# Two transformer layers: attention, retention and pooling mixers, dense and expert FFNs

A Trainium2 kernel in Tile, and a series of changes to it. Each change is traced through the code, then its result is given.

`run` goes through setup, a mixer, a dense feed-forward part, a second mixer and `experts`, each with pools of its own beside shared ones. Weights stream through `wload` by DMA into ring slots; `split` cuts them into high and low F32R parts on ScalarE and VectorE, and TensorE sums three products in PSUM; in `up`, the weights of a position without a 128-slot block are not split. In `experts` each entry of `RUNS` passes through `up`, `down` and `combine`, while `gather` for the next run is issued between the chunks of `up`. A block of fewer than 128 slots keeps inputs and activations in one `few` tile, a 128-slot block uses `xh`, `xl` and `ma2` tiles of tag `acts`, and tokens over capacity go through a `For_i` loop. Data dependencies and slot hand-over order the engines: a tile gets its slot at its first write and returns it after its last reader.

## The inputs

The reference program's inputs, by name, type and shape:

~~~text
x: float32 [1, 256, 1024]
c: float32 [1, 1024]
ctx: float32 [1, 256, 1024]
c_ctx: float32 [1024]
w_mod: float32 [2, 1024, 6144]
b_mod: float32 [2, 6144]
norm_pre_mix: float32 [2, 1024]
norm_post_mix: float32 [2, 1024]
norm_pre_ffn: float32 [2, 1024]
norm_post_ffn: float32 [2, 1024]
w_in: float32 [2, 1024, 2048]
w_out: float32 [2, 1024, 1024]
q_norm: float32 [2, 64]
k_norm: float32 [2, 64]
ret_decay_logit: float32 [2, 2, 4]
pool_w: float32 [2, 4, 64, 64]
pool_scale: float32 [2, 256]
ffn_w1: float32 [1, 1024, 2816]
ffn_w3: float32 [1, 1024, 2816]
ffn_w2: float32 [1, 2816, 1024]
moe_router: float32 [1, 1024, 8]
moe_w1: float32 [1, 8, 1024, 2816]
moe_w3: float32 [1, 8, 1024, 2816]
moe_w2: float32 [1, 8, 2816, 1024]
~~~

## The kernel

This version passes the check below. Parts that the changes do not touch are left out, as marked.

~~~python
import math
from contextlib import ExitStack
from itertools import chain
import numpy as np
import concourse.bass as bass
import concourse.tile as tile
from concourse import mybir
F32 = mybir.dt.float32
F32R = mybir.dt.float32r
I32 = mybir.dt.int32
AF = mybir.ActivationFunctionType
OP = mybir.AluOpType
DVE, ACT, PE = mybir.EngineType.DVE, mybir.EngineType.Activation, mybir.EngineType.PE
AX = mybir.AxisListType
PSUM = bass.MemoryType.PSUM
DRAM = bass.MemoryType.DRAM
D = 1024
KB = 8
SEQ = 256
FF = 2816
FB = 22
NE = 8
EPS = 1e-6
WINDOWS = (2, 4, 8, 16)
SLOTS = (64, 160, 128, 128, 64, 64, 64, 64)
RUNS = ((0,), (2,), (4,), (3,), (5,), (1, 6), (7,))
SCRATCH = 4096
RING2, RING3 = 3, 6
MA = 3
NFILL, SPL, FILLS = 2, 4, (1, 1)
SPIN0, SPIN1, SPIN2 = 15, 5, 2
C_ID, C_TRI, C_IOTA, C_I8, C_CAP, C_COS, C_SIN, C_END = np.cumsum([0, 128, 128, 256, 8, 8, 128, 128]).tolist()
def shape_constants():
    c = np.zeros((128, C_END), np.float32)
    c[:, C_ID:C_ID + 128] = np.eye(128)
    c[:, C_TRI:C_TRI + 128] = np.triu(np.ones((128, 128)), 1)
    c[:, C_IOTA:C_IOTA + 256] = np.arange(256)
    c[:, C_I8:C_I8 + 8] = np.arange(8)
    c[:, C_CAP:C_CAP + 8] = SLOTS
    n = 16
    inv = (np.float32(10000.0) ** (-np.arange(n, dtype=np.float32) / n)).astype(np.float32)
    t = np.arange(SEQ)
    pos = np.stack([t // 64, t % 64], 1).astype(np.float32)
    ang = (pos[:, :, None] * inv).astype(np.float32).astype(np.float64)
    cos = np.stack([np.cos(ang), np.cos(ang)], 2).reshape(2, 128, 64)
    sin = np.stack([-np.sin(ang), np.sin(ang)], 2).reshape(2, 128, 64)
    for i in range(2):
        c[:, C_COS + 64 * i:C_COS + 64 * i + 64] = cos[i]
        c[:, C_SIN + 64 * i:C_SIN + 64 * i + 64] = sin[i]
    dist = (np.arange(384)[None, :] - 128 - np.arange(128)[:, None]).astype(np.float32)
    pool = np.zeros((4, SEQ, SEQ))
    for g, w in enumerate(WINDOWS):
        lo = np.clip(t - w // 2, 0, SEQ)
        hi = np.clip(t + w // 2, 0, SEQ)
        m = t[:, None]
        pool[g] = ((m >= lo) & (m < hi)) / (hi - lo) - (m == t)
    pool = pool.reshape(4, 2, 128, SEQ).transpose(2, 1, 0, 3).reshape(128, 2 * 4 * SEQ)
    return c, dist, np.ascontiguousarray(pool.astype(np.float32))
def finish(steps):
    for _ in steps:
        pass
def weave(main, side, ratio):
    due = 0.0
    for _ in main:
        due += ratio
        while due >= 1:
            due -= 1
            next(side, None)
class Net:
    def __init__(self, tc, I, out, dbg=None):
        self.tc, self.nc, self.I, self.out, self.dbg = tc, tc.nc, I, out, dbg or {}
    def dump(self, name, ap):
        if name in self.dbg:
            self.nc.gpsimd.dma_start(self.dbg[name], ap)
    def latest(self, *engines):
        done = self.nc.cur_bb.bb.instructions
        return [next(i for i in reversed(done) if i.engine == e) for e in engines]
    def behind(self, instructions):
        es = ExitStack()
        for i in instructions:
            es.enter_context(self.tc.issue_after(i))
        return es
    def mm(self):
        return self.ps.tile([128, 512], F32, name="mm", tag="mm", bufs=4)
    def at(self):
        return self.ps.tile([128, 512], F32, name="at", tag="at", bufs=self.nat)
    def md(self):
        return self.ps.tile([128, 512], F32, name="md", tag="md", bufs=1)
    def four(self):
        return [self.at(), self.at(), self.at(), self.md()]
    def s4(self, shape, name, dt=F32):
        return self.tmp.tile(shape, dt, name=name, tag="s4", bufs=5)
    def s2(self, shape, name, dt=F32):
        return self.tmp.tile(shape, dt, name=name, tag="s2", bufs=5)
    def junk(self):
        return self.tmp.tile([128, D], F32, name="junk", tag="junk", bufs=1)
    def features(self):
        return [self.tmp.tile([128, KB, 512], F32R, name=i, tag=i, bufs=1) for i in ("hh", "hl")]
    def rsqrt(self, y, x, pool, scale=1.0):
        v = self.nc.vector
        w = x.shape[-1]
        t = pool.tile([128, w], F32, name="rsq_t", tag="rsq_t", bufs=4)
        q = pool.tile([128, w], F32, name="rsq_q", tag="rsq_q", bufs=4)
        v.tensor_scalar(y.bitcast(I32), x.bitcast(I32), -0.5, float(0x5F3759DF), op0=OP.mult, op1=OP.add)
        v.tensor_mul(t, y, y)
        v.scalar_tensor_tensor(t, t, -3 / 16 * scale, x, op0=OP.mult, op1=OP.mult)
        v.scalar_tensor_tensor(y, t, 9 / 16 * scale, y, op0=OP.add, op1=OP.mult)
        v.tensor_mul(t, y, y)
        v.scalar_tensor_tensor(t, t, 64 / 9 / scale ** 2, x, op0=OP.mult, op1=OP.mult)
        v.scalar_tensor_tensor(q, t, -10 / 3, t, op0=OP.add, op1=OP.mult)
        v.scalar_tensor_tensor(y, q, 5.0, y, op0=OP.add, op1=OP.mult)
    def split(self, hi, lo, x):
        self.nc.scalar.activation(hi, x, AF.Copy)
        self.nc.vector.tensor_sub(lo, x, hi.bitcast(F32))
    def wload(self, src, a, n):
        r = self.rings[self.turn % len(self.rings)]
        self.turn += 1
        t = r.tile([128, 2048], F32, name="w", tag="w")
        self.nc.sync.dma_start(t, src)
        return t.rearrange("p (a n) -> p a n", a=a)
    def wsplit(self, x, place=None):
        a, n = x.shape[1], x.shape[2]
        if place is None:
            self.hturn += 1
            p = self.hls[self.hturn % len(self.hls)]
            place = [p.tile([128, 1024], F32R, name=i, tag=i) for i in ("wh", "wl")]
        h, l = place
        hv = h.rearrange("p (a n) -> p a n", a=a)
        lv = l.rearrange("p (a n) -> p a n", a=a)
        self.split(hv, lv, x)
        return hv, lv
    def block(self, src, n, k):
        return self.wload(src[k * n // 2048], 2048 // n, n)
    def units(self, src, n, back=False, pace=0, ahead=None, place=lambda k: None, order=None):
        a = 2048 // n
        for k in order or range(0, KB, a):
            w = ahead or self.block(src, n, k)
            ahead = None
            js = list(range(0, a, a // 2))
            if back and k + a == KB:
                js.reverse()
            for j in js:
                yield k + j, a // 2, self.wsplit(w[:, j:j + a // 2], place(k + j))
            self.fill(pace)
    def product(self, units, outs, op, tail):
        units = iter(units)
        total = KB
        done, held = 0, []
        first = True
        for k0, nk, w in units:
            if len(held) == 0 and total - done > tail * nk:
                for k in range(nk):
                    for t in outs:
                        op(outs[t], t, k0 + k, w[0][:, k], w[1][:, k], first, False)
                    first = False
                yield
# ... lines 157 to 159 left out
        n = sum(h[1] for h in held)
        for t in outs:
            i = 0
            for k0, nk, w in held:
                for k in range(nk):
                    i += 1
                    op(outs[t], t, k0 + k, w[0][:, k], w[1][:, k], first and i == 1, i == n)
            yield
    def mm3(self, out, a, b, start, stop):
        mm = self.nc.tensor.matmul
        mm(out, lhsT=a[0], rhs=b[0], start=start, stop=False)
        mm(out, lhsT=a[0], rhs=b[1], start=False, stop=False)
        mm(out, lhsT=a[1], rhs=b[0], start=False, stop=stop)
    def spin(self, p, n, w):
        for _ in range(n):
            self.nc.tensor.matmul(p[:, :w], lhsT=self.ident, rhs=self.cst[:, :w], start=True, stop=True)
    def setup(self):
        nc, tc, I = self.nc, self.tc, self.I
        k = self.const
        def con(shape, name, dt=F32):
            return k.tile(shape, dt, name=name)
        tmp_ = tc.tile_pool(name="tmp", bufs=1, reuse_waits="tile")
        tmp = tmp_.__enter__()
        cvec = tmp.tile([16, 128], F32, name="cvec")
# ... lines 184 to 190 left out
        rows = tmp.tile([52, 128], F32, name="rows")
# ... lines 192 to 202 left out
        cs = tmp.tile([16, 128], F32, name="cs")
# ... lines 204 to 226 left out
        self.gscr = self.scr.tile([2, 2, 2, D], F32, name="gscr")
    def decays(self):
        nc, I = self.nc, self.I
        con = lambda shape, name: self.const.tile(shape, F32, name=name)
# ... lines 231 to 233 left out
        na, u, s, s2, r_ = (tmp.tile([128, 16], F32, name=f"dec{i}", bufs=1) for i in range(5))
# ... lines 235 to 252 left out
    def source(self, i):
        src = self.I["x"] if i < 2 else self.I["ctx"]
        return src[(i % 2) * 128:(i % 2) * 128 + 128]
    def mod_group(self, l, g, ms=(), split=0):
        nc, I = self.nc, self.I
        tile_ = lambda name: self.tmp.tile([128, 512], F32, name=name, tag="mod", bufs=2)
# ... lines 259 to 302 left out
        def col(i, j0):
            dst = self.modc[l][i]
            nc.vector.tensor_copy(dst.rearrange("p m (j f) -> p f j m", j=2), tv[:, :, j0:j0 + 2, 0:2])
        def scale(i, gain):
            s = self.modc[l][i]
            f = self.fcol[:, gain:gain + 8]
            for m in range(2):
                nc.vector.scalar_tensor_tensor(s[:, m], s[:, m], 1.0, f, op0=OP.add, op1=OP.mult)
# ... lines 311 to 325 left out
    def fill(self, n=1):
        for _ in range(n):
            next(self.filler, None)
    def gate_tile(self, l, g, m):
        t = self.s4([128, D], "gate")
        s = self.gscr[l, g, m]
        self.nc.gpsimd.dma_start(t, bass.AP(tensor=s.tensor, offset=s.offset, ap=[[0, 128], [1, D]]))
        return t
    def rstd(self, src, junk, n=D):
        nc = self.nc
        w = len(src)
        ss = self.small.tile([128, w, 2], F32, name="ss", tag="ss", bufs=6)
        for i, pieces in enumerate(src):
            for j, x in enumerate(pieces):
                nc.scalar.activation(junk[i][:, :x.shape[-1]], x, AF.Square, accum_out=ss[:, i, j:j + 1])
        return self.scale(ss if len(src[0]) == 2 else ss[:, :, 0:1], n)
    def scale(self, ss, n, r=None):
        nc = self.nc
        w = ss.shape[1]
        ms = self.small.tile([128, w], F32, name="ms", tag="ms", bufs=6)
        if ss.shape[2] == 2:
            nc.vector.scalar_tensor_tensor(ms, ss[:, :, 0], n * EPS, ss[:, :, 1], op0=OP.add, op1=OP.add)
        else:
            nc.vector.tensor_scalar(ms, ss[:, :, 0], n * EPS, None, op0=OP.add)
        if r is None:
            r = self.small.tile([128, w], F32, name="rstd", tag="rstd", bufs=6)
        self.rsqrt(r, ms, self.small, n ** 0.5)
        return r
    def begin(self, xin, hh, hl, wq):
        nc, v = self.nc, self.nc.vector
        A, B = self.modc[0][:2]
# ... lines 357 to 362 left out
        for q in range(4):
# ... lines 364 to 385 left out
            for b, t in enumerate(tr):
# ... lines 387 to 391 left out
                for m in range(2):
# ... lines 393 to 395 left out
                    else:
                        v.tensor_scalar(h[:, c], t[:, c], A[:, m, k:k + 1], B[:, m, k:k + 1], op0=OP.mult, op1=OP.add)
                self.split(hh[:, k], hl[:, k], h)
            yield
    def table_tiles(self):
        T = lambda name, *shape: self.tmp.tile([128, *shape], F32, name=name)
        return ([T(f"gain{l}", 2, 64) for l in range(2)],
                [T(f"rope{l}", 2, 2, 2, 64) for l in range(2)],
                [T(name, 384) for name in ("dist", "rf", "rb")])
    def tables(self):
# ... lines 406 to 418 left out
        for gain, rope in zip(self.gain, self.rope):
            v.tensor_scalar(gain[:, 0], gain[:, 0], 0.125, None, op0=OP.mult)
            for i in range(2):
                for t in range(2):
# ... lines 423 to 425 left out
                    for h in range(2):
                        v.tensor_mul(r5[:, :, h], sinv[:, t, :, h], g5[:, :, 1 - h])
        v.tensor_scalar(rf, dist, 0.0, None, op0=OP.max)
        v.tensor_scalar(rb, dist, -1.0, 0.0, op0=OP.mult, op1=OP.max)
    def prenorm(self, l, which, m, hh, hl):
        nc = self.nc
        A, B = self.modc[l][which], self.modc[l][which + 1]
# ... lines 433 to 438 left out
        for k0 in range(0, KB, 2):
# ... lines 440 to 446 left out
            for k in range(2):
# ... lines 448 to 450 left out
                else:
                    nc.vector.tensor_scalar(h[:, k], p[:, 256 * k:256 * k + 256], a, b, op0=OP.mult, op1=OP.add)
            self.split(hh[:, k0:k0 + 2, c], hl[:, k0:k0 + 2, c], h)
    def postnorm(self, l, which, tiles, src, g):
        nc = self.nc
# ... lines 456 to 467 left out
    def mixer(self, l, pool, xin=None):
# ... lines 469 to 471 left out
        QT = (0, 1, 2, 3) if need else (0, 1)
        QN = 128 * len(QT)
        rate = 2 if need else 1
        hh, hl = self.features() if need else self.fh
        s4, s2 = self.s4, self.s2
        sl = lambda shape, name, dt=F32: pool.tile(shape, dt, name=name, tag="sl", bufs=4)
# ... lines 478 to 481 left out
        ahead = self.tc.tile_pool(name=f"early{l}", bufs=1, side="right", reuse_waits="tile")
        early = ahead.__enter__()
        def tok(cols, n, tiles, evac, ahead=None, tail=1):
            out = {t: self.mm() for t in tiles}
            def op(o, t, k, wh, wl, start, stop):
                s = slice(t * 128, t * 128 + 128)
                self.mm3(o[:, :n], (hh[:, k, s], hl[:, k, s]), (wh, wl), start, stop)
            yield from self.product(self.units(I["w_in"][l, cols // 256:(cols + n) // 256], n, pace=rate * 512 // n, ahead=ahead), out, op, tail)
            for t in tiles:
                evac(t, out[t])
        qk = {}
        def ev_q(t, p):
            if t not in qk:
                qk[t] = sl([128, 10, 64], "qk")
            nc.scalar.activation(qk[t][:, 0:8].rearrange("p h d -> p (h d)"), p, AF.Copy)
        vt = pool.tile([128, 4, 128], F32, name="vt")
        def ev_kv(t, p):
            if t not in qk:
                qk[t] = sl([128, 10, 64], "qk")
            nc.scalar.activation(qk[t][:, 8:10].rearrange("p h d -> p (h d)"), p[:, 0:128], AF.Copy)
            nc.scalar.activation(vt[:, t], p[:, 128:256], AF.Copy)
        qT = early.tile([128, 8, QN], F32R, name="qT")
        kT = early.tile([128, 2, 2, 512], F32R, name="kT")
        def prep(t):
# ... lines 506 to 510 left out
            ss = self.small.tile([128, 10], F32, name="qss", tag="qss")
            v.tensor_reduce(ss[:, :nh], sq[:, :nh], axis=AX.X, op=OP.add)
            v.tensor_scalar(ss[:, :nh], ss[:, :nh], 1.0 / 64, EPS, op0=OP.mult, op1=OP.add)
            r = self.small.tile([128, 10], F32, name="qr", tag="qr")
# ... lines 515 to 579 left out
        mha, mla = (pool.tile([128, 4, QN], F32R, name=f"mixa{i}") for i in range(2))
        def attend():
# ... lines 582 to 584 left out
            for pr in range(4):
                kv = pr // 2
                pT = {}
                for h in (2 * pr, 2 * pr + 1):
# ... lines 589 to 591 left out
                    for t in QT:
# ... lines 593 to 598 left out
                        mx = self.small.tile([128, 1], F32, name="mx", tag="mx", bufs=4)
                        v.tensor_reduce(mx, sp[:, :n], axis=AX.X, op=OP.max, negate=True)
                        sm = self.small.tile([128, 1], F32, name="sm", tag="sm", bufs=4)
# ... lines 602 to 626 left out
            def op_qk(o, b, k, wh, wl, start, stop):
                n = QN if b < 2 else 512
                s = slice(b * 128, b * 128 + 128)
                self.mm3(o[:, :n], (wh[:, s], wl[:, s]), (hh[:, k, :n], hl[:, k, :n]), start, stop)
# ... lines 631 to 649 left out
        sg = sl([128, len(QT), 256], "sg")
        pp = sl([128, len(QT), 256], "pp")
        def ev_gp(t, p):
            nc.scalar.activation(sg[:, t], p[:, 0:256], AF.Copy)
            v.tensor_copy(pp[:, t], p[:, 256:512])
        def values():
            yield from tok(1280, 256, (0, 1, 2, 3), lambda t, p: nc.scalar.activation(rv[:, t], p[:, :256], AF.Copy))
            r3 = rv.rearrange("p t (h d) -> p (t h) d", d=64)
            mu = self.small.tile([128, 16], F32, name="mu", tag="mu", bufs=1)
            v.tensor_reduce(mu, r3, axis=AX.X, op=OP.add)
            v.tensor_scalar(mu, mu, 1.0 / 64, None, op0=OP.mult)
            v.tensor_tensor(r3, r3, mu[:, :, None].to_broadcast([128, 16, 64]), op=OP.subtract)
        def pool_tokens():
            band, ys = [], []
            for m in range(2):
                t = pool.tile([128, 4, 256], F32, name="band", tag="band", bufs=2)
                nc.sync.dma_start(t, I["band"][:, m * 1024:(m + 1) * 1024].rearrange("p (g t) -> p g t", g=4))
                band.append(t)
            wp = pool.tile([128, 2, 128], F32, name="wp")
# ... lines 669 to 690 left out
            mp.extend(pool.tile([128, 2, QN], F32R, name="mp", tag="band", bufs=2) for _ in range(2))
# ... lines 692 to 700 left out
        if need:
            res = self.es.enter_context(self.tc.tile_pool(name="res", bufs=1, side="right", reuse_waits="tile"))
            self.res_t = [res.tile([128, D], F32, name=f"res{i}") for i in range(2)]
            self.ctx_pool = self.tc.tile_pool(name="resc", bufs=1, side="right", reuse_waits="tile")
            res = self.ctx_pool.__enter__()
            self.res_t += [res.tile([128, D], F32, name=f"res{i}") for i in (2, 3)]
            for i in range(4):
                nc.gpsimd.dma_start(self.res_t[i], self.source(i))
        else:
            self.ctx_pool.__exit__(None, None, None)
            more = self.es.enter_context(self.tc.tile_pool(name="ring2", bufs=RING2, side="right", reuse_waits="tile"))
            self.rings = [self.ring] * 4 + [more] * RING2
            self.route = self.es.enter_context(self.tc.tile_pool(name="route", bufs=1, side="right", reuse_waits="tile"))
            self.router()
        def mixed(k, s):
            return (mha[:, k, s], mla[:, k, s]) if k < 4 else [t[:, k % 2, s] for t in (mr if k < 6 else mp)]
# ... lines 717 to 731 left out
        def retain():
            ro = sl([128, len(QT), 4, 64], "ro")
            pair = []
            for hd in range(4):
# ... lines 736 to 739 left out
                def win(d):
                    return bass.AP(tensor=d.tensor, offset=d.offset, ap=[list(d.ap[0]), [128, 2], [1, 256]])
                def scores(r, kt, q0, d):
                    sp = self.at()
                    for i, t in enumerate((kt + 1, kt)):
                        s = slice(t * 128, t * 128 + 128)
                        for j, q in enumerate((ret["qd"], ret["qz"])):
                            nc.tensor.matmul(sp[:, i * 256:i * 256 + 256], lhsT=ret["kp"][:, hd, s], rhs=q[:, hd, q0:q0 + 256],
                                             start=j == 0, stop=j == 1)
                    v.tensor_tensor(r, sp.rearrange("p (a q) -> p a q", a=2), win(d), op=OP.mult)
# ... lines 750 to 759 left out
                if hd % 2:
                    op = self.at()
                    for side in range(len(sides)):
                        n = len(sides[side])
                        for b in range(n):
                            for i, (h, x) in enumerate(pair):
# ... lines 766 to 777 left out
        def normed(p, ro, b):
            nq = len(QT)
            nt = nq * 2
            x = p[:, :QN].rearrange("p (t h d) -> p t h d", h=2, d=64)
# ... lines 782 to 784 left out
            var = self.small.tile([128, 8], F32, name="var", tag="var")
            v.tensor_reduce(var[:, :nt].rearrange("p (t h) -> p t h", h=2), sq[:, :nq], axis=AX.X, op=OP.add)
            v.tensor_scalar(var[:, :nt], var[:, :nt], 1.0 / 64, EPS, op0=OP.mult, op1=OP.add)
            rr = self.small.tile([128, 8], F32, name="rr", tag="rr")
# ... lines 789 to 800 left out
        order = (2, 3, 0, 1) if need else QT
        outs = {(t, i): self.mm() for t in order for i in range(1 if need else 2)}
        def op_out(o, to, k, wh, wl, start, stop):
            t, i = to
            s = slice(t * 128, t * 128 + 128)
            c = slice(0, 512) if need else slice(i * 512, i * 512 + 512)
            self.mm3(o, mixed(k, s), (wh[:, c], wl[:, c]), start, stop)
        w = I["w_out"][l]
        if need:
            side = self.product(self.units(w[0:2], 512, back=True, pace=1), outs, op_out, 1)
        else:
            side = self.product(self.units(w, 1024, pace=1, order=(0, 2, 6, 4)), outs, op_out, 2)
        weave(retain(), side, 0.75 if need else 1.5)
        finish(side)
        if need:
            more = {(t, 1): o for t, o in zip(order, self.four())}
            outs.update(more)
            u = self.units(w[2:4], 512, pace=1,
                           place=lambda k: [sl([128, 1024], "wx", F32R) for _ in range(2)] if k >= 4 else None)
            finish(self.product(u, more, op_out, 4))
        g = {}
        if need:
            post = lambda t: self.postnorm(l, 0, (t,), [[outs[t, 0], outs[t, 1]]], g)
            for t in order[:2]:
                post(t)
            self.rest = lambda: [post(t) for t in order[2:]]
        else:
            self.logits([[outs[t, 0], outs[t, 1]] for t in order])
    def router(self):
        nc, v = self.nc, self.nc.vector
        A, B = self.modc[1][2], self.modc[1][3]
        early = lambda shape, name: self.route.tile(shape, F32, name=name)
# ... lines 833 to 848 left out
    def product_router(self, src):
        nc = self.nc
        xT = self.tmp.tile([128, KB, 256], F32, name="xT", tag="hh", bufs=1)
# ... lines 852 to 870 left out
    def logits0(self):
        self.l0 = self.small.tile([128, 2, NE], F32, name="l0", bufs=1)
        self.nc.vector.tensor_copy(self.l0, self.product_router(self.res_t))
    def logits(self, outs):
        nc, v = self.nc, self.nc.vector
        res, l0 = self.res_t[:2], self.l0
        gate = self.gate_tile(1, 0, 0)
        pn = [self.s4([128, D], "pn") for _ in outs]
        halves = [(t, half, slice(half * 512, half * 512 + 512)) for t in range(2) for half in range(2)]
        ss = self.small.tile([128, 2, 2], F32, name="ss", tag="ss", bufs=6)
        for t, half, c in halves:
            nc.scalar.activation(self.junk()[:, :512], outs[t][half], AF.Square, accum_out=ss[:, t, half:half + 1])
            v.tensor_mul(pn[t][:, c], outs[t][half], gate[:, c])
        r = self.scale(ss, D)
        f = self.product_router(pn)
        ss = self.small.tile([128, 2, 2], F32, name="ss", tag="ss", bufs=6)
# ... lines 887 to 892 left out
        for t in range(2):
            v.scalar_tensor_tensor(self.lgt[:, t], l0[:, t], self.rs[:, t:t + 1], self.bias, op0=OP.mult, op1=OP.add)
    def up(self, h, hh, hl, c):
        o, (wh, wl) = h
        for k in range(KB):
            self.mm3(o[:, c], (wh[:, k], wl[:, k]), (hh[:, k, c], hl[:, k, c]), k == 0, k == KB - 1)
    def dense(self, pool):
        nc, I = self.nc, self.I
        v = nc.vector
        hh, hl = self.features()
        acc = [pool.tile([128, D], F32, name=f"acc{t}") for t in range(4)]
        fb = 0
        for part, nb in enumerate((6, 6, 6, 4)):
            ah = pool.tile([128, 6, 512], F32R, name="ah", tag="ah", bufs=1)
            al = pool.tile([128, 6, 512], F32R, name="al", tag="al", bufs=1)
            for b0 in range(0, nb, 2):
# ... lines 909 to 911 left out
                if fb + b0 == 0:
                    self.prenorm(0, 2, 1, hh, hl)
                    parts.append(split(1))
                    with self.behind(self.latest(DVE, ACT)):
# ... lines 916 to 921 left out
                else:
                    steps = None
                    for m in (1, 0):
                        if m == 0:
                            self.prenorm(0, 2, m, hh, hl)
                        for b in blocks:
                            for h in b:
                                self.up(h, hh, hl, slice(256 * m, 256 * m + 256))
                for b in range(2):
                    if steps:
                        for h, c in steps[2 * b:2 * b + 2]:
                            self.up(h, hh, hl, c)
                    (h1, _), (h3, _) = blocks[b]
                    g = self.s2([128, 512], "g")
# ... lines 936 to 967 left out
        g = {m: self.gate_tile(0, 1, m) for m in (1, 0)}
        self.fh = hh, hl = self.features()
        self.ahead = self.block(I["w_in"][1, 2:3], 256, 0)
        for m in (1, 0):
            for t in (2 * m, 2 * m + 1):
                self.postnorm(0, 1, (t,), [[acc[t][:, 0:512], acc[t][:, 512:]]], g)
            if m:
                self.prenorm(1, 0, m, hh, hl)
                self.fill(NFILL)
    def experts(self, pool):
        nc, I = self.nc, self.I
        v = nc.vector
        sm = lambda shape, name, dt=F32: pool.tile(shape, dt, name=name)
        cst = self.cst
        i8 = cst[:, C_I8:C_I8 + 8]
        onesr = pool.tile([128, 128], F32R, name="onesr", tag="G", bufs=1)
        tri = pool.tile([128, 128], F32R, name="tri", tag="GT", bufs=1)
        v.tensor_copy(onesr, self.ones)
        v.tensor_copy(tri, cst[:, C_TRI:C_TRI + 128])
        A, B = self.modc[1][2], self.modc[1][3]
# ... lines 988 to 1017 left out
        accs = pool.tile([128, 2, D], F32, name="macc", tag="hT", bufs=1)
        pieces = [accs[:, t, c:c + 512] for t in range(2) for c in (0, 512)]
        iota = cst[:, C_IOTA:C_IOTA + 256]
        def places(name, base, n, rk, w, bufs):
            P = pool.tile([128, 2, 128], F32, name=name, tag=name, bufs=bufs)
            for t in range(2):
                v.tensor_scalar(P[:, t].rearrange("p (a s) -> p a s", s=n),
                                iota[:, None, base:base + n].to_broadcast([128, 128 // n, n]), rk(t), w(t) if w else None,
                                op0=OP.is_equal, **(dict(op1=OP.mult) if w else {}))
            return P
        def gather(base, n, rk, w):
            P = places("P", base, n, rk, w, 1)
            if n < 128:
                few = pool.tile([128, 4, 8 * n], F32, name="few", tag=f"few{n}", bufs=1 + n // 64)
                xs = few[:, 0].rearrange("p (k s) -> p k s", s=n)
            else:
                xh = pool.tile([128, KB, 128], F32R, name="xh", tag="xh", bufs=1)
                xl = pool.tile([128, KB, 128], F32R, name="xl", tag="xl", bufs=1)
            for q in range(2):
                p = self.at()
                for k in range(4):
                    d = (4 * q + k) * 128
                    for t in range(2):
                        nc.tensor.matmul(p[:, k * 128:k * 128 + n], lhsT=res[t][:, d:d + 128], rhs=P[:, t, :n],
                                         start=t == 0, stop=t == 1)
                xg = xs[:, 4 * q:4 * q + 4] if n < 128 else pool.tile([128, 4, 128], F32, name="xg", tag="xg", bufs=1)
                for k in range(4):
                    kk = 4 * q + k
                    a, b = A[:, 0, kk:kk + 1], B[:, 0, kk:kk + 1]
                    if q:
                        nc.scalar.activation(xg[:, k, :n], p[:, k * 128:k * 128 + n], AF.Identity, scale=a, bias=b)
                    else:
                        v.tensor_scalar(xg[:, k, :n], p[:, k * 128:k * 128 + n], a, b, op0=OP.mult, op1=OP.add)
                s = slice(4 * q, 4 * q + 4)
                if n == 128:
                    self.split(xh[:, s], xl[:, s], xg)
            return (xh, xl) if n == 128 else (xs, few)
        def act(n, h1, h3, w, before, few):
            nb = w // 128
            c = w if n == 128 else max(128, w * n // 128)
            r = w * n // c
            s1 = pool.tile([128, 512], F32, name="mg", tag="mg", bufs=2)
# ... lines 1060 to 1064 left out
            if n == 128:
                a = before[-1][2] if len(before) % 2 else pool.tile([128, 4, 512], F32R, name="ma2", tag="acts", bufs=MA)
                o = a[:, 2 * (len(before) % 2):][:, :2]
                self.split(o[:, 0, :w], o[:, 1, :w], p[:, :w])
                o = o.rearrange("p i (b s) -> p i b s", s=128)
                return o[:, 0], o[:, 1], a
            g = few[:, 1 + len(before) // 2, 4 * n * (len(before) % 2):][:, :4 * n]
            nc.scalar.activation(g[:, :nb * n].rearrange("p (j i s) -> p i j s", i=c // 128, s=n),
                                 p[:, :nb * n].rearrange("p (i j s) -> p i j s", i=c // 128, s=n), AF.Copy)
            return (g.rearrange("p (b s) -> p b s", s=n),)
        def up(w1, w3, xs, ns):
            aT = [[] for _ in xs]
            late = []
            for c0 in range(0, FF, 512):
# ... lines 1079 to 1086 left out
                for i, w in enumerate((w1, w3)):
                    for k0, nk, t, us in self.units2(w, c0, n, 128 in ns):
                        for x, h, m in zip(xs, hs, ns):
                            if m < 128:
                                c = max(128, n * m // 128)
                                for k in range(k0, k0 + nk):
                                    for j in range(n // c):
# ... lines 1094 to 1104 left out
                        late = ()
                late = (dst.append(act(m, h1, h3, n, dst, x[1])) for m, x, (h1, h3), dst, n in zip(ns, xs, hs, aT, [n] * len(ns)))
                if c0 + n == FF:
                    finish(late)
# ... lines 1109 to 1129 left out
        def combine(base, n, rk, gt_, y, first, last=False):
            sums = []
            p = self.at()
            G = places("G", base, n, rk, None, 1)
# ... lines 1134 to 1137 left out
            GT = pool.tile([128, 256], F32R, name="GT", tag="GT", bufs=1)
            nc.scalar.activation(GT, p[:, :256], AF.Copy)
            gcol = pool.tile([128, 1], F32, name="gcol", tag="gcol", bufs=2)
# ... lines 1141 to 1146 left out
            ys = pool.tile([128, 4, 512], F32R, name="ys", tag="acts", bufs=MA)
# ... lines 1148 to 1152 left out
            for t in range(2):
                for half in range(2):
                    o = sums[2 * t + half] if last else self.at()
                    r = slice(0, 128) if n == 128 else slice(64 * half, 64 * half + 64)
                    for i, x in enumerate(parts[half % len(parts)]):
                        nc.tensor.matmul(o, lhsT=GT[r, t * 128:(t + 1) * 128], rhs=x[r], start=i == 0 and not last, stop=i == 1)
                    a = pieces[2 * t + half]
# ... lines 1160 to 1164 left out
        def weights(e, static):
            def at_(name):
                a = I[name]
                return a[e] if static else a[bass.ds(e, 1)].rearrange("o b p n -> (o b) p n")
            w1, w3, w2 = at_("moe_w1"), at_("moe_w3"), at_("moe_w2")
            return w1, w3, lambda f: w2[f // 2]
        def ready(pos, t):
            ns = [min(128, SLOTS[pos] - b) for b in range(0, SLOTS[pos], 128)]
            t[pos] = ns, []
            for i, n in enumerate(ns):
                if pos:
                    t[pos][1].append(gather(128 * i, n, lambda t: rankp[:, t, pos:pos + 1], lambda t: rs[:, t:t + 1]))
                else:
                    t[pos][1].append(gather(0, n, lambda t: before[:, t, 0:1], first_w))
                yield
        def last_gate():
            g = pool.tile([128, D], F32, name="fgate", tag="xh", bufs=1)
            s = self.gscr[1, 1, 0]
            nc.gpsimd.dma_start(g, bass.AP(tensor=s.tensor, offset=s.offset, ap=[[0, 128], [1, D]]))
            return g
        def output(outs, src, g):
            for t in range(2):
                ss = self.small.tile([128, 1, 2], F32, name="ss", tag="ss", bufs=6)
                for half in range(2):
                    c = slice(half * 512, half * 512 + 512)
                    junk = pool.tile([128, 512], F32, name="junk", tag="mg", bufs=2)
                    nc.scalar.activation(junk, src[2 * t + half], AF.Square, accum_out=ss[:, 0, half:half + 1])
                    v.tensor_mul(outs[2 * t + half], src[2 * t + half], g[:, c])
                r = self.scale(ss, D)
                for half in range(2):
                    c = slice(half * 512, half * 512 + 512)
                    v.scalar_tensor_tensor(outs[2 * t + half], outs[2 * t + half], r, res[t][:, c], op0=OP.mult, op1=OP.add)
                    nc.sync.dma_start(self.out[t * 128:(t + 1) * 128, c], outs[2 * t + half])
        first = True
        cur = {}
        first_w = lambda t: w0[:, t:t + 1]
        finish(ready(0, cur))
        with self.behind(self.latest(DVE, ACT)):
# ... lines 1203 to 1249 left out
            v.tensor_sub(over[:, :NE], cnt, capE)
            v.tensor_scalar(over[:, :NE], over[:, :NE], 0.0, None, op0=OP.max)
            v.tensor_reduce(over[:, NE:NE + 1], over[:, :NE], axis=AX.X, op=OP.max)
            overi = sm([128, NE + 1], "overi", I32)
            v.tensor_copy(overi, over)
            rest = sm([128, 2, NE], "rest")
            v.tensor_tensor(rest, rank, capE[:, None].to_broadcast([128, 2, NE]), op=OP.subtract)
        for i, run in enumerate(RUNS):
            if i == 1:
                n_over = nc.values_load(overi[0:1, NE:NE + 1], min_val=0, max_val=SEQ)
            if i == len(RUNS) - 1:
                fgate = last_gate()
            ups, w2s = [], []
# ... lines 1263 to 1271 left out
            nxt = {}
            side = chain(*(ready(pos, nxt) for pos in (RUNS[i + 1] if i + 1 < len(RUNS) else ())))
            hold = self.behind([] if i else routed)
            for c, aTs in enumerate(zip(*ups)):
                if c > 0:
                    next(side, None)
                else:
                    hold.close()
            finish(side)
            *_, yss = zip(*(down(w2, aT, cur[pos][0]) for pos, aT, w2 in zip(run, aTs, w2s)))
            for pos, ys in zip(run, yss):
                for b, (n, y) in enumerate(zip(cur[pos][0], ys)):
                    sums = combine(128 * b, n, lambda t: rankp[:, t, pos:pos + 1], lambda t: gatep[:, t, pos:pos + 1], y, first,
                                   i == len(RUNS) - 1)
                    first = False
            cur = nxt
        outs = pool.tile([128, 4, 512], F32, name="outs", tag="few64", bufs=2)
        outs = [outs[:, i] for i in range(4)]
        output(outs, sums, fgate)
        for a, o in zip(pieces, sums):
            nc.scalar.activation(a, o, AF.Copy)
        with self.tc.If(n_over > 0):
            with self.tc.For_i(0, NE, 1) as e:
                n_e = nc.values_load(overi[0:1, bass.ds(e, 1)], min_val=0, max_val=SEQ)
                for base in (0, 128):
                    with self.tc.If(n_e > base):
                        col = pool.tile([128, 2, 2, 1], F32, name="col", tag="col", bufs=1)
                        nc.sync.dma_start(col[:, 0], rest[:, :, bass.ds(e, 1)])
                        nc.sync.dma_start(col[:, 1], gate[:, :, bass.ds(e, 1)])
# ... lines 1301 to 1306 left out
                        combine(base, 128, rk, lambda t: col[:, 1, t], y, False)
            output(outs, pieces, last_gate())
    def units2(self, w, c0, n, split):
        a = 2048 // n
        for k in range(0, KB, a):
            t = self.wload(w[c0 // 256 + k // a], a, n)
            yield k, a, t, [self.wsplit(t[:, j:j + a // 2]) for j in range(0, a, a // 2)] if split else None
    def run(self, upto=9):
        tc, nc = self.tc, self.nc
        with ExitStack() as es:
            self.es = es
            def pools(es, **bufs):
                p = lambda n, **a: es.enter_context(tc.tile_pool(name=f"{n}_{part}", reuse_waits="tile", **a))
                for n, b in bufs.items():
                    setattr(self, n, p(n, bufs=b, space=PSUM) if n == "ps" else p(n, bufs=b))
            self.const = es.enter_context(tc.tile_pool(name="const", bufs=1))
            self.small = es.enter_context(tc.tile_pool(name="small", bufs=2))
            self.ring = es.enter_context(tc.tile_pool(name="ring", bufs=4))
            self.rings, self.turn = [self.ring], 0
            self.scr = es.enter_context(tc.tile_pool(name="scr", bufs=1, space=DRAM))
            self.nat, part = 3, "setup"
            with ExitStack() as trunk:
                pools(trunk, ps=1, hl=3, tmp=1)
                self.hls, self.hturn = [self.hl], 0
                self.setup()
                part = "mix0"
                with ExitStack() as ph:
                    pools(ph, work=1)
                    xin = []
                    for i in range(4):
                        t = self.s4([128, D], "xin")
                        nc.sync.dma_start(t, self.source(i))
                        xin.append(t)
                    self.filler = chain(*(self.mod_group(l, g) for l, g in ((0, 1), (0, 2))))
                    self.mixer(0, self.work, xin)
                    self.fill(99)
                for i in range(4):
# ... lines 1344 to 1347 left out
                with ExitStack() as ph:
                    pools(ph, hx=1, work=1)
                    self.hls = [self.hl] * 3 + [self.hx]
                    self.filler = chain(self.mod_group(1, 0, (0, 1), KB), self.mod_group(1, 1, (0,), KB), self.mod_group(1, 2, (0,), SPL))
                    self.dense(self.work)
                for i in range(4):
                    self.dump(f"y0_{i}", self.res_t[i])
                if upto < 2:
                    return
                part = "mix1"
                with ExitStack() as ph:
                    pools(ph, work=1)
                    self.hls = [self.hl]
                    self.mixer(1, self.work)
                    self.fill(99)
                for i in range(2):
                    self.dump(f"x1_{i}", self.res_t[i])
                if upto < 3:
                    return
            self.nat, part = 4, "moe"
            pools(es, ps=1, hl=3, work=1)
            self.hls = [self.hl]
            more = es.enter_context(tc.tile_pool(name="ring3", bufs=RING3, side="right", reuse_waits="tile"))
            n = self.turn % len(self.rings)
            self.rings, self.turn = self.rings[n:] + self.rings[:n] + [more] * RING3, 0
            self.experts(self.work)
_ONE = ("ffn_w1", "ffn_w3", "ffn_w2", "moe_router", "moe_w1", "moe_w3", "moe_w2", "x", "c", "ctx")
_INS = ("x", "c", "ctx", "c_ctx", "w_mod", "b_mod", "norm_pre_mix", "norm_post_mix", "norm_pre_ffn", "norm_post_ffn",
        "w_in", "w_out", "q_norm", "k_norm", "ret_decay_logit", "pool_w", "pool_scale", "ffn_w1", "ffn_w3", "ffn_w2",
        "moe_router", "moe_w1", "moe_w3", "moe_w2")
def blocks(w, *widths):
    out, c = [], 0
    for n in widths:
        a = 2048 // n
        x = w[..., c:c + n].reshape(*w.shape[:-2], -1, a, 128, n)
        out.append(np.moveaxis(x, -3, -2).reshape(*w.shape[:-2], -1, 128, 2048))
        c += n
    return np.concatenate(out, -3)
# ... lines 1386 to 1401 left out
def host_arrays(inputs):
    arrays = {}
    for name in _INS:
        a = np.asarray(inputs[name])
        if name in _ONE:
            a = a.reshape(a.shape[1:])
        arrays[name] = np.ascontiguousarray(packed(name, a))
    arrays["cst"], arrays["dist"], arrays["band"] = shape_constants()
    return arrays
def kernel(**inputs):
# ... lines 1412 to 1415 left out
    for name, a in host_arrays(inputs).items():
        arrays[f"in_{name}_dram"] = a
        I[name] = nc.dram_tensor(f"in_{name}_dram", a.shape, mybir.dt.from_np(a.dtype), kind="ExternalInput").ap()
    out = nc.dram_tensor("out_0_dram", (SEQ, D), F32, kind="ExternalOutput").ap()
# ... lines 1420 to 1424 left out
~~~

## The check

Each version is built for the chip and then run in the instruction-level simulator with its race detector on. The run must end, and the outputs must be finite and agree with the reference within bounds. A version can fail by a data race (a PSUM bank conflict among them), a semaphore race, a deadlock, NaN or inf, wrong values, a read of memory that it has not written, or a refusal by the build. The simulator fills memory that was never written with NaN and refuses most reads of bytes that still belong to an earlier tile. Tile gives a tile its slot at its first write; tiles of one tag take their slots in the order in which the code first writes them, while other ready work may be reordered; a deadlock over slots is found when the kernel is built.

## Change 1, to the kernel above

~~~diff
--- before.py
+++ after.py
@@ -22,13 +22,14 @@
 NE = 8
 EPS = 1e-6
 WINDOWS = (2, 4, 8, 16)
-SLOTS = (64, 160, 128, 128, 64, 64, 64, 64)
-RUNS = ((0,), (2,), (4,), (3,), (5,), (1, 6), (7,))
+SLOTS = (128, 160, 128, 128, 128, 64, 64, 64)
+RUNS = ((0,), (2,), (3,), (4,), (7,), (1, 6), (5,))
 SCRATCH = 4096
 RING2, RING3 = 3, 6
 MA = 3
 NFILL, SPL, FILLS = 2, 4, (1, 1)
 SPIN0, SPIN1, SPIN2 = 15, 5, 2
+LENT = {11: "few64"}
 C_ID, C_TRI, C_IOTA, C_I8, C_CAP, C_COS, C_SIN, C_END = np.cumsum([0, 128, 128, 256, 8, 8, 128, 128]).tolist()
 def shape_constants():
     c = np.zeros((128, C_END), np.float32)
@@ -113,9 +114,13 @@
         self.nc.scalar.activation(hi, x, AF.Copy)
         self.nc.vector.tensor_sub(lo, x, hi.bitcast(F32))
     def wload(self, src, a, n):
-        r = self.rings[self.turn % len(self.rings)]
-        self.turn += 1
-        t = r.tile([128, 2048], F32, name="w", tag="w")
+        tag = self.lent.pop(0) if self.lent else None
+        if tag:
+            t = self.work.tile([128, 2048], F32, name="w", tag=tag, bufs=MA if tag == "acts" else 1)
+        else:
+            r = self.rings[self.turn % len(self.rings)]
+            self.turn += 1
+            t = r.tile([128, 2048], F32, name="w", tag="w")
         self.nc.sync.dma_start(t, src)
         return t.rearrange("p (a n) -> p a n", a=a)
     def wsplit(self, x, place=None):
@@ -1028,7 +1033,7 @@
         def gather(base, n, rk, w):
             P = places("P", base, n, rk, w, 1)
             if n < 128:
-                few = pool.tile([128, 4, 8 * n], F32, name="few", tag=f"few{n}", bufs=1 + n // 64)
+                few = pool.tile([128, 4, 8 * n], F32, name="few", tag=f"few{n}", bufs=1)
                 xs = few[:, 0].rearrange("p (k s) -> p k s", s=n)
             else:
                 xh = pool.tile([128, KB, 128], F32R, name="xh", tag="xh", bufs=1)
@@ -1285,7 +1290,7 @@
                                    i == len(RUNS) - 1)
                     first = False
             cur = nxt
-        outs = pool.tile([128, 4, 512], F32, name="outs", tag="few64", bufs=2)
+        outs = pool.tile([128, 4, 512], F32, name="outs", tag="few64", bufs=1)
         outs = [outs[:, i] for i in range(4)]
         output(outs, sums, fgate)
         for a, o in zip(pieces, sums):
@@ -1322,7 +1327,7 @@
             self.const = es.enter_context(tc.tile_pool(name="const", bufs=1))
             self.small = es.enter_context(tc.tile_pool(name="small", bufs=2))
             self.ring = es.enter_context(tc.tile_pool(name="ring", bufs=4))
-            self.rings, self.turn = [self.ring], 0
+            self.rings, self.turn, self.lent = [self.ring], 0, []
             self.scr = es.enter_context(tc.tile_pool(name="scr", bufs=1, space=DRAM))
             self.nat, part = 3, "setup"
             with ExitStack() as trunk:
@@ -1365,11 +1370,12 @@
                 if upto < 3:
                     return
             self.nat, part = 4, "moe"
-            pools(es, ps=1, hl=3, work=1)
+            pools(es, ps=1, hl=4, work=1)
             self.hls = [self.hl]
             more = es.enter_context(tc.tile_pool(name="ring3", bufs=RING3, side="right", reuse_waits="tile"))
             n = self.turn % len(self.rings)
             self.rings, self.turn = self.rings[n:] + self.rings[:n] + [more] * RING3, 0
+            self.lent = [LENT.get(i) for i in range(max(LENT) + 1)]
             self.experts(self.work)
 _ONE = ("ffn_w1", "ffn_w3", "ffn_w2", "moe_router", "moe_w1", "moe_w3", "moe_w2", "x", "c", "ctx")
 _INS = ("x", "c", "ctx", "c_ctx", "w_mod", "b_mod", "norm_pre_mix", "norm_post_mix", "norm_pre_ffn", "norm_post_ffn",
~~~

The change resizes `SLOTS`, reorders `RUNS`, cuts `few64` to one buffer, raises `hl` to four and lends `few64` to the twelfth expert-phase `wload`. Two things are to be checked: whether the lent load gets and gives back `few64` without waiting on work that needs it, and whether a next run's `gather` into `few64` can wait for the current run's `down` without a cycle.

`self.lent` becomes eleven `None` entries and then `"few64"`. `units2` at `n` = 512 has `a` = 4, two loads per matrix, so a chunk of `up` makes four, and the twelfth is the `w3` load with `k` = 4 at `c0` = 1024 of run `(0,)`. Position 0 has 128 slots, so its `gather` fills `xh` and `xl`, and nothing holds `few64` yet. The load's readers are the two `wsplit` calls, which need only `hl` slots. They return the slot long before position 7's `few`, gathered during run `(4,)`.

The holders then are the `few` tiles of positions 7, 6 and 5, then `outs`, all `bufs=1`. Position 6's `gather` is issued during run `(7,)`: its matmuls fill two of four `at` banks, and the copies into `few` wait for position 7's `down`. That `down` takes `w2, aT, cur[pos][0]`, nothing from `nxt`, so it proceeds. Position 5 waits likewise on position 6's `down`, and `outs` follows position 5's. Runs `(0,)`, `(2,)` and `(3,)` hand on `xh` and `xl` in the same way: the next `gather` writes them once the current `up` has read them, and that `up` takes only its weights and its own run's `xs` and `ns`. In bytes, the dropped `few64` buffer frees 8 KiB per partition, and a fourth `wh` and `wl` take 2 × 4 KiB.

Verdict: it passes the check.

Result: the version passed the check.

## Change 2, on top of change 1

~~~diff
--- before.py
+++ after.py
@@ -22,8 +22,8 @@
 NE = 8
 EPS = 1e-6
 WINDOWS = (2, 4, 8, 16)
-SLOTS = (128, 160, 128, 128, 128, 64, 64, 64)
-RUNS = ((0,), (2,), (3,), (4,), (7,), (1, 6), (5,))
+SLOTS = (64, 160, 128, 128, 64, 64, 64, 64)
+RUNS = ((0,), (2,), (4,), (3,), (5,), (1, 6), (7,))
 SCRATCH = 4096
 RING2, RING3 = 3, 6
 MA = 3
~~~

The change restores the earlier `SLOTS` and `RUNS` while keeping the single `few64` buffer and the `LENT` entry at index 11. Two things are to be checked: whether the lent `wload` can take the `few64` slot without waiting on position 0's `few`, whose readers need that load, and whether successive 64-slot runs can hand the one slot from `down` to the next `gather`.

`SLOTS[0]` is 64, so `finish(ready(0, cur))` calls `gather` with `n` = 64 and writes position 0's `few` under `few64`, `bufs=1`, before the first run. `few[:, 0]` is the `xs` that every chunk of `up` reads, and rows 1 to 3 take the results of `act` for `down`. `self.lent` names `few64` at index 11. A 512-wide chunk makes four loads, so index 11 is the `w3` load with `k` = 4 at `c0` = 1024, inside run `(0,)`.

That DMA needs the one slot of the tag, and position 0's `few` holds it. `few` is released only after its readers, among them the matmuls for `k` = 4 to 7 of this `w3` chunk, which multiply `xs` with this very `w`. Those matmuls wait for the DMA, and the DMA waits for them: one slot, two tiles, a closed circle.

Among later runs, position 6's `gather` waits for position 5's `down`, which reads nothing from `nxt`. That hand-over has no circle, but it queues behind the lent load in the tag's order and never starts.

Verdict: it deadlocks.

Result: the version deadlocked.

~~~text
DeadlockException: Deadlock detected!
Tile G_8409 (needed by I-8410, InstTensorScalarPtr from kernel.py::1029) is waiting for a slot of tag 'G' (without tag= or offset=, a tile's tag is its name) of pool 'work_moe' (bufs=1); all of that tag's slots are held by G_7499.
Tile w_7275 (needed by I-7276, InstDMACopy from kernel.py::124) is waiting for a slot of tag 'few64' of pool 'work_moe' (bufs=1); all of that tag's slots are held by few_7019.
Tile P_8540 (needed by I-8541, InstTensorScalarPtr from kernel.py::1029) is waiting for a slot of tag 'P' (without tag= or offset=, a tile's tag is its name) of pool 'work_moe' (bufs=1); all of that tag's slots are held by P_7744.
[cut]
~~~

## Change 3, on top of change 1

~~~diff
--- before.py
+++ after.py
@@ -114,13 +114,9 @@
         self.nc.scalar.activation(hi, x, AF.Copy)
         self.nc.vector.tensor_sub(lo, x, hi.bitcast(F32))
     def wload(self, src, a, n):
-        tag = self.lent.pop(0) if self.lent else None
-        if tag:
-            t = self.work.tile([128, 2048], F32, name="w", tag=tag, bufs=MA if tag == "acts" else 1)
-        else:
-            r = self.rings[self.turn % len(self.rings)]
-            self.turn += 1
-            t = r.tile([128, 2048], F32, name="w", tag="w")
+        r = self.rings[self.turn % len(self.rings)]
+        self.turn += 1
+        t = r.tile([128, 2048], F32, name="w", tag="w")
         self.nc.sync.dma_start(t, src)
         return t.rearrange("p (a n) -> p a n", a=a)
     def wsplit(self, x, place=None):
~~~

The change makes `wload` always take its tile from `self.rings`, so `self.lent` is still set but no longer read. Two things are to be checked: whether every load, the twelfth and later included, gets a ring slot whose earlier readers do not wait on that load, and whether the single `few64` slot passes between `gather`, `down` and `outs` without a cycle.

`self.rings` in `experts` has seven rotated entries for `ring` (4 slots) and `ring2` (3 slots), then `[more] * RING3`, six: thirteen entries for thirteen slots. Indices 7 to 12 are `ring3`, so the twelfth load, index 11, is the fifth tile of a six-slot pool that nothing used earlier. From index 13 on a load takes over the slot of an earlier load of its ring pool. That tile's readers are `wsplit` calls or matmuls of an earlier place in the code. They wait for `hl` slots and `mm` or `at` banks freed by earlier work of their own or earlier chunks, which rests on earlier loads only. A chunk makes at most eight loads, in run `(1, 6)`, so thirteen suffice.

No load enters `few64` now, so its first holder is position 7's `few`. Position 6's `gather`, issued in run `(7,)`, fills two of four `at` banks and waits for position 7's `down`. That call gets `aT` and `cur[pos][0]`, never `nxt`, so it runs and frees the slot. Position 5 follows position 6's `down`. `outs` is written from the last `sums`, after position 5's `down`, also with `bufs=1`.

Verdict: it passes the check.

Result: the version passed the check.

## Change 4, on top of change 1

~~~diff
--- before.py
+++ after.py
@@ -1375,7 +1375,6 @@
             more = es.enter_context(tc.tile_pool(name="ring3", bufs=RING3, side="right", reuse_waits="tile"))
             n = self.turn % len(self.rings)
             self.rings, self.turn = self.rings[n:] + self.rings[:n] + [more] * RING3, 0
-            self.lent = [LENT.get(i) for i in range(max(LENT) + 1)]
             self.experts(self.work)
 _ONE = ("ffn_w1", "ffn_w3", "ffn_w2", "moe_router", "moe_w1", "moe_w3", "moe_w2", "x", "c", "ctx")
 _INS = ("x", "c", "ctx", "c_ctx", "w_mod", "b_mod", "norm_pre_mix", "norm_post_mix", "norm_pre_ffn", "norm_post_ffn",
~~~

The change removes the assignment that fills `self.lent` before `experts`, leaving the empty list set at the start of `run`. Two things are to be checked: whether `wload` with an empty `self.lent` gives each load a ring slot whose earlier readers do not depend on it, and whether `few64` with one buffer serves positions 7, 6 and 5 and then `outs` in turn.

`run` sets `self.rings, self.turn, self.lent = [self.ring], 0, []`, and no other line fills the list now. In `wload`, `tag = self.lent.pop(0) if self.lent else None` yields `None` without a pop, so every load takes the `else` branch. The expert phase cycles through 4 + 3 + 6 = 13 entries, matching the slots of `ring`, `ring2` and `ring3`. From index 13 on a load therefore waits for the readers of an earlier load of its ring pool. Those readers need splits, `mm` banks and inputs that rest on loads of their own or earlier chunks, and a chunk makes at most four loads per position. None waits on the new load.

The tag `few64` is opened by `gather` for positions 7, 6 and 5 and by `outs`, each with `bufs=1` and 2048 F32 values per partition. Position 6's copies into `few` wait in run `(7,)` with two of four `at` banks taken. Position 7's `down` depends on `up` of its own run and not on `nxt`, so it completes and hands the slot on. Position 6's `down` frees it for position 5, and position 5's `down` precedes the `sums` that `outs` is written from.

Verdict: it passes the check.

Result: the version passed the check.

## Change 5, to the kernel above

~~~diff
--- before.py
+++ after.py
@@ -1285,7 +1285,7 @@
                                    i == len(RUNS) - 1)
                     first = False
             cur = nxt
-        outs = pool.tile([128, 4, 512], F32, name="outs", tag="few64", bufs=2)
+        outs = pool.tile([128, 4, 512], F32, name="outs", tag="acts", bufs=MA)
         outs = [outs[:, i] for i in range(4)]
         output(outs, sums, fgate)
         for a, o in zip(pieces, sums):
~~~

The change allocates the final `outs` tile under tag `acts` with `MA` buffers in place of tag `few64`. Two things are to be checked: whether the `ma2` and `ys` tiles of the overflow `For_i` loop can all get slots while `outs` stays live for the second `output`, and whether `outs` gets its slot once the last run's `acts` tiles are read.

`up` walks `range(0, FF, 512)`, six chunks, and `act` at `n == 128` opens a new `ma2` under `acts` at each even `len(before)`: three tiles, kept for `down`. `combine` opens `ys` under the same tag. `MA` is 3, and the `For_i` body works on 128-slot blocks, ending in `combine(base, 128, rk, lambda t: col[:, 1, t], y, False)`, so the body uses all three slots. `outs` is written by `output(outs, sums, fgate)` ahead of the loop and again by `output(outs, pieces, last_gate())` behind it, one tile live across the loop.

The loop is scheduled as a discrete unit, so the slots of its body must be free when it starts: three needed, one held by `outs`, two free. `outs` is released after the second `output`, which stands behind the loop, and the loop waits for `outs`. The circle closes at build time, whatever `n_over` is.

The last run `(7,)` has 64 slots, takes no `ma2`, and its `ys` is read by the matmuls into `sums` before `outs` is written. So `outs` does get a slot, and the loop cannot start.

Verdict: it deadlocks.

Result: the version deadlocked.

~~~text
DeadlockException: Deadlock detected!
Tile ma2_12650 (needed by I-12461, BassTileLoopBlock from kernel.py::1294) is waiting for a slot of tag 'acts' of pool 'work_moe' (bufs=3); only 1 of that tag's slots is held (by outs_12407), but this control-flow block can't start until as many are free as its body uses.
If the tiles on a line above must be live at the same time, raise bufs= for their tag or give some of them another tag.
  line 1420, in kernel: with tile.TileContext(nc) as tc:
~~~

## Change 6, on top of change 1

~~~diff
--- before.py
+++ after.py
@@ -1370,7 +1370,7 @@
                 if upto < 3:
                     return
             self.nat, part = 4, "moe"
-            pools(es, ps=1, hl=4, work=1)
+            pools(es, ps=1, hl=3, work=1)
             self.hls = [self.hl]
             more = es.enter_context(tc.tile_pool(name="ring3", bufs=RING3, side="right", reuse_waits="tile"))
             n = self.turn % len(self.rings)
~~~

The change lowers the `hl` pool of the expert phase from four buffers to three. Two things are to be checked: whether three `wh` and `wl` slots cover every split pair that `units2` and `down` hold before the readers release them, and whether the first run's 128-slot `up` can advance through those slots past the load lent from `few64` without a cyclic wait.

`units2` yields `[self.wsplit(t[:, j:j + a // 2]) for j in range(0, a, a // 2)]`, two pairs per load, each `wh` and `wl` 1024 columns wide. A given `k` lies in one half of the tile, so a matmul reads one pair and waits for no other. Three slots hold one load's two pairs and one pair of the next. `wsplit` is the only printed writer of these tags, so `down` is bound to the same pair, 1024 columns, one block `f` of width `D`. A pair leaves when its own matmuls are done.

In run `(0,)` position 0 has 128 slots and lives in `xh` and `xl`, so the twelfth load finds `few64` unheld. It is the `w3` load with `k` = 4 at `c0` = 1024. Counting two pairs per load from zero, its pairs 22 and 23 follow pairs 19 and 20 in the three slots. Those belong to the `w1` load with `k` = 4 and the `w3` load with `k` = 0, whose matmuls read nothing of the lent tile. They finish, the two splits run, and `few64` is free again before position 7's `gather` in run `(4,)`.

Verdict: it passes the check.

Result: the version passed the check.
